# A change to a kernel

A Trainium2 kernel in Tile. Each change is traced through the code before it is run; then its result is given, and at the end why.

## The inputs

From the reference program:

~~~python
D_MODEL = 1024
BATCH = 1
SEQ = 256
DEPTH = 2
N_EVEN = (DEPTH + 1) // 2
N_ODD = DEPTH // 2
D_FF = 2816
RMS_EPS = 1e-6
MIX_WIDTH = D_MODEL
GMLP_WIDTH = MIX_WIDTH // 2
GMLP_GROUPS = 4
GMLP_GROUP_DIM = GMLP_WIDTH // GMLP_GROUPS
GMLP_CHUNK = 128
MOBA_WIDTH = MIX_WIDTH - GMLP_WIDTH
MOBA_HEAD_DIM = 128
MOBA_HEADS = MOBA_WIDTH // MOBA_HEAD_DIM
MOBA_BLOCK = 256
MOBA_TOPK = 3
MOBA_Q_CHUNK = 64
ROPE_THETA = 500000.0
ROT_DIM = MOBA_HEAD_DIM // 4
HYB_IN_WIDTH = 2 * GMLP_WIDTH + 3 * MOBA_WIDTH
CONV_WIDTH = 3
CONV_DIM = D_MODEL
NEG_INF = -1e30
kernel_name = 'hybrid_gmlp_moba_shortconv_macaron'
_drawn_inputs = setup_inputs
def setup_inputs(seed: int = 0) -> dict:
    key = jax.random.key(seed)
    ks = jax.random.split(key, 16)
    def nrm(k, shape, fan_in):
        return jax.random.normal(k, shape, jnp.float32) * (fan_in ** -0.5)
    def gain(k, shape):
        return 1.0 + 0.02 * jax.random.normal(k, shape, jnp.float32)
    return {
        'x': jax.random.normal(ks[0], (BATCH, SEQ, D_MODEL), jnp.float32),
        'positions': jnp.broadcast_to(jnp.arange(SEQ, dtype=jnp.int32)[None, :], (BATCH, SEQ)),
        'ffn_norm': gain(ks[1], (DEPTH, 2, D_MODEL)),
        'ffn_w_gate': nrm(ks[2], (DEPTH, 2, D_MODEL, D_FF), D_MODEL),
        'ffn_w_up': nrm(ks[3], (DEPTH, 2, D_MODEL, D_FF), D_MODEL),
        'ffn_w_down': nrm(ks[4], (DEPTH, 2, D_FF, D_MODEL), D_FF),
        'mix_norm': gain(ks[5], (DEPTH, D_MODEL)),
        'hyb_w_in': nrm(ks[6], (N_EVEN, D_MODEL, HYB_IN_WIDTH), D_MODEL),
        'gmlp_v_norm': gain(ks[7], (N_EVEN, GMLP_WIDTH)),
        'gmlp_w_s': nrm(ks[8], (N_EVEN, GMLP_GROUPS, GMLP_CHUNK, GMLP_CHUNK), GMLP_CHUNK),
        'gmlp_b_s': 1.0 + 0.1 * jax.random.normal(ks[9], (N_EVEN, GMLP_GROUPS, GMLP_CHUNK), jnp.float32),
        'hyb_w_out': nrm(ks[10], (N_EVEN, MIX_WIDTH, D_MODEL), MIX_WIDTH),
        'conv_w_in': nrm(ks[11], (N_ODD, D_MODEL, 3 * CONV_DIM), D_MODEL),
        'conv_w': nrm(ks[12], (N_ODD, CONV_WIDTH, CONV_DIM), CONV_WIDTH),
        'conv_w_out': nrm(ks[13], (N_ODD, CONV_DIM, D_MODEL), CONV_DIM),
        'final_norm': gain(ks[14], (D_MODEL,)),
    }
def setup_inputs(seed=0):
    import zlib
    import numpy as np
    out = dict(_drawn_inputs(seed))
    spreads = {}
    factors = {'ffn_norm': 2.903, 'gmlp_v_norm': 24.603, 'final_norm': 8.257, 'gmlp_b_s': 3.157}
    for name, (base, spread) in spreads.items():
        noise = np.random.default_rng([zlib.crc32(name.encode()), seed]).standard_normal(out[name].shape)
        drawn = base * np.exp(spread * noise) if base else spread * noise
        out[name] = jnp.asarray(drawn.astype(out[name].dtype))
    for name, factor in factors.items():
        out[name] = (out[name] * factor).astype(out[name].dtype)
    return out
~~~

## The kernel

This version passes the check below. Parts that the changes do not touch are left out, as marked.

~~~python
import math
from contextlib import ExitStack
import numpy as np
import concourse.bass as bass
import concourse.tile as tile
from concourse import mybir
from concourse._compat import with_exitstack
F32 = mybir.dt.float32
FR = mybir.dt.float32r
I32 = mybir.dt.int32
AF = mybir.ActivationFunctionType
ALU = mybir.AluOpType
AX = mybir.AxisListType
PSUM = bass.MemoryType.PSUM
P = 128
S = 256
NT = S // P
D = 1024
KB = D // P
FF = 2816
FB = FF // P
EPS = 1e-6
H = 4
HD = 128
HALF = 16
NEG = -1e30
RAW_BUFS = 5
HI_BUFS = 4
LO_BUFS = 4
AHEAD = 3
ORDER = "nnsnsnsnssnsnsnsnsnssnsssn"
class Item:
    def __init__(self, loads, split, sums=(), drop=None):
        self.loads, self.sums, self.split = loads, sums, split
        self.drop = [split] if drop is None else drop
class Weights:
    def __init__(self, nc, pool, items):
        self.nc, self.pool, self.items = nc, pool, items
        self.src = [load for item in items for load in item.loads]
        self.loaded = self.summed = self.highs = self.lows = self.used = 0
        self.raw, self.parts, self.queue = {}, {}, []
        self.free = [f"raw{i}" for i in range(RAW_BUFS)]
    def load_piece(self, i, s, e):
        name, src = self.src[i]
        if name not in self.raw:
            tag = self.free.pop(0)
            self.raw[name] = self.pool.tile(list(src.shape), F32, tag=tag, bufs=1, name="raw"), tag
            self.loaded = i + 1
        self.nc.sync.dma_start(self.raw[name][0][:, s:e], src[:, s:e])
    def load(self):
        while self.loaded < len(self.src) and self.free:
            self.load_piece(self.loaded, 0, self.src[self.loaded][1].shape[1])
    def tile(self, i):
        return self.raw[self.items[i].split][0]
    def part(self, i, tag):
        parts = self.parts.setdefault(i, {})
        if tag not in parts:
            parts[tag] = self.pool.tile(list(self.tile(i).shape), FR, tag=tag,
                                        bufs=HI_BUFS if tag == "whi" else LO_BUFS, name=f"{tag}{i}")
        return parts[tag]
    def sums(self, n):
        while self.summed < min(len(self.items), n):
            for dst, x, y, op in self.items[self.summed].sums:
                self.nc.vector.tensor_tensor(self.raw[dst][0], self.raw[x][0], self.raw[y][0], op=op)
            self.summed += 1
    def high(self, i, s, e):
        self.nc.scalar.activation(self.part(i, "whi")[:, s:e], self.tile(i)[:, s:e], AF.Copy)
        self.highs = i + 1
    def low(self, i, s, e):
        hi, lo, raw = self.part(i, "whi"), self.part(i, "wlo"), self.tile(i)
        self.nc.vector.tensor_tensor(lo[:, s:e], raw[:, s:e], hi[:, s:e].bitcast(F32), op=ALU.subtract)
        self.lows = i + 1
        if e == raw.shape[1]:
            for name in self.items[i].drop:
                self.free.append(self.raw.pop(name)[1])
            self.load()
    def afterwards(self, fn):
        self.queue.append(fn)
    def catch_up(self):
        n = min(len(self.items), self.used + AHEAD)
        while self.highs < n:
            self.sums(self.highs + 1)
            self.high(self.highs, 0, self.tile(self.highs).shape[1])
        self.flush(min(len(self.items), self.used + AHEAD - 1))
        self.sums(self.used + AHEAD + 1)
    def flush(self, n=None):
        while self.lows < (self.highs if n is None else n):
            self.low(self.lows, 0, self.tile(self.lows).shape[1])
        queue, self.queue = self.queue, []
        for fn in queue:
            fn()
    def next(self, later=False):
        i = self.used
        self.used += 1
        if not later:
            self.catch_up()
        parts = self.parts.pop(i)
        return parts["whi"], parts["wlo"]
@with_exitstack
def block_kernel(ctx: ExitStack, tc: tile.TileContext, a, out):
    nc = tc.nc
    const = ctx.enter_context(tc.tile_pool(name="const", bufs=1))
    wpool = ctx.enter_context(tc.tile_pool(name="w", bufs=1))
    act = ctx.enter_context(tc.tile_pool(name="act", bufs=1))
    psum = ctx.enter_context(tc.tile_pool(name="psum", bufs=1, space=PSUM))
    ctx.enter_context(tc.manual_schedule())
    turns = {"ps": 0, "m": 0}
    def ps(i=None):
        if i is None:
            i = turns["ps"] = (turns["ps"] + 1) % 3
        return psum.tile([P, 2, 512], F32, tag=f"ps{i}", bufs=1, name="ps")
    def misc(i=None):
        if i is None:
            i = turns["m"] = (turns["m"] + 1) % 2
        return psum.tile([P, 512], F32, tag=f"m{i}", bufs=1, name="misc")
    def cols(w):
        return w.rearrange("(kb p) c -> p kb c", p=P)
    names = iter(range(1 << 20))
    def chunk(src):
        name = next(names)
        return Item([(name, src)], name)
    def plain_unit(g, u, c):
        for k in range(0, KB, 4):
            for w in (g, u):
                yield chunk(w[:, k:k + 4, c])
    def sum_unit(g, u, c):
        b11, b12, b21, b22 = (next(names) for _ in range(4))
        lo, hi = slice(0, 4), slice(4, 8)
        yield Item([(b11, u[:, lo, c])], b11, drop=[])
        yield Item([(b12, g[:, lo, c])], b11, [(b11, b11, b12, ALU.subtract)], drop=[])
        yield Item([(b22, g[:, hi, c])], b11, [(b11, b11, b22, ALU.subtract)], drop=[])
        yield Item([], b22, drop=[])
        yield Item([], b12, [(b12, b12, b22, ALU.add)], drop=[b12, b22])
        yield Item([(b21, u[:, hi, c])], b21, drop=[])
        yield Item([], b11, [(b11, b11, b21, ALU.add)], drop=[b11, b21])
    def unit_cols(j):
        return slice(256 + j * 512, 256 + (j + 1) * 512)
    def ffn_items(l, s, natural):
        g, u, d = (cols(a[n][l, s]) for n in ("ffn_w_gate", "ffn_w_up", "ffn_w_down"))
        yield chunk(g[:, :, :256])
        yield chunk(u[:, :, :256])
        plain = (i for j in (0, 2, 4) for i in plain_unit(g, u, unit_cols(j)))
        sums = (i for j in (1, 3) for i in sum_unit(g, u, unit_cols(j)))
        for c in ORDER:
            yield next(plain if c == "n" else sums)
        if natural:
            for c in range(2):
                for f in range(0, FB, 4):
                    yield chunk(d[:, f:min(f + 4, FB), c * 512:(c + 1) * 512])
        else:
            for dp in range(KB // 2):
                for f in range(0, FB, 8):
                    yield chunk(d[:, f:min(f + 8, FB), dp * 256:(dp + 1) * 256])
    def all_items():
        yield from ffn_items(0, 0, False)
        w = cols(a["hyb_w_in"][0])
        u = 0
        for c in (2, 3, 1, None, 4, None):
            if c is None:
                yield chunk(w[:, :, u * 256:(u + 1) * 256])
                u += 1
            else:
                for k in range(0, KB, 4):
                    yield chunk(w[:, k:k + 4, c * 512:(c + 1) * 512])
        w = cols(a["hyb_w_out"][0])
        for c in range(4):
# ... lines 167 to 177 left out
    W = Weights(nc, wpool, list(all_items()))
    ident = const.tile([P, P], F32, name="ident")
# ... lines 180 to 182 left out
    ones = const.tile([P, P], F32, name="ones")
    nc.vector.memset(ones, 1.0)
    causal = const.tile([P, NT * P], F32, name="causal")
# ... lines 186 to 188 left out
    warm = const.tile([P, 1], F32, name="warm")
    gains = {}
    def gain_rows(dma, sources):
        rows = act.tile([P, P], F32, tag="rows", bufs=2, name="rows")
        nc.vector.memset(rows, 0.0)
        r0 = 0
        for _, v in sources:
            dma.dma_start(rows[r0:r0 + v.shape[0]], v)
            r0 += v.shape[0]
        def columns():
            m = misc(1)
            nc.tensor.transpose(m[:, :P], rows, ident)
            g = const.tile([P, r0], F32, name=f"gains_{sources[0][0]}")
            nc.vector.tensor_copy(g, m[:, :r0])
            c = 0
            for name, v in sources:
                gains[name] = g[:, c:c + v.shape[0]]
                c += v.shape[0]
        return columns
    def gain(name, i):
        return gains[name][:, i:i + 1]
    def mm_t(dst, w, x, start, stop):
        whi, wlo = w
        nc.tensor.matmul(dst, whi, x, start=start, stop=False, skip_group_check=True)
        nc.tensor.matmul(dst[:, :S], wlo, x[:, :S], start=False, stop=stop, skip_group_check=True)
    def mm_run(dst, ws, xs, start, stop):
        n = len(xs)
        for k in range(0, n, 2):
            for i in (k, k + 1):
                nc.tensor.matmul(dst, ws[i][0], xs[i], start=start and i == 0, stop=False, skip_group_check=True)
            for i in (k, k + 1):
                nc.tensor.matmul(dst[:, :S], ws[i][1], xs[i][:, :S], start=False, stop=stop and i == n - 1,
                                 skip_group_check=True)
    def mm_s(dst, w, x, start, stop):
        whi, wlo = w
        nc.tensor.matmul(dst[:, :S], whi, x[:, :S], start=start, stop=False, skip_group_check=True)
        nc.tensor.matmul(dst[:, :S], whi, x[:, S:], start=False, stop=False, skip_group_check=True)
        nc.tensor.matmul(dst[:, :S], wlo, x[:, :S], start=False, stop=stop, skip_group_check=True)
    def mm_n(dst, x, w, start, stop):
        (whi, wlo), (xhi, xlo) = w, x
        nc.tensor.matmul(dst, xhi, whi, start=start, stop=False, skip_group_check=True)
        nc.tensor.matmul(dst, xhi, wlo, start=False, stop=False, skip_group_check=True)
        nc.tensor.matmul(dst, xlo, whi, start=False, stop=stop, skip_group_check=True)
    def rsqrt(dst, src, scale, bias=EPS):
        n = src.shape[-1]
        def tmp(name, dtype=F32):
            return act.tile([P, n], dtype, tag=f"rs_{name}{n}", bufs=1, name=f"rs_{name}")
        v, h, q, z = tmp("v"), tmp("h", I32), tmp("q"), tmp("z")
        nc.vector.tensor_scalar(v, src, scale, bias, op0=ALU.mult, op1=ALU.add)
# ... lines 238 to 248 left out
    def rsqrt_root(dst, src, scale, bias):
        v, q, y = (act.tile([P, 1], F32, tag=f"rr_{name}", bufs=1, name=f"rr_{name}") for name in "vqy")
        nc.scalar.activation(y, src, AF.Sqrt, scale=scale, bias=bias)
        nc.vector.tensor_scalar(v, src, scale, bias, op0=ALU.mult, op1=ALU.add)
        nc.vector.reciprocal(y, y)
        nc.vector.scalar_tensor_tensor(q, y, -0.5, y, op0=ALU.mult, op1=ALU.mult)
        nc.vector.tensor_tensor(q, q, v, op=ALU.mult)
        nc.vector.scalar_tensor_tensor(dst, q, 1.5, y, op0=ALU.add, op1=ALU.mult)
    def half(t, b):
        return t[:, b * S:(b + 1) * S]
    xT = [const.tile([P, 2 * S], F32, name=f"xT{c}") for c in range(KB // 2)]
    class Norm:
        def __init__(self, gain_of):
            self.gain_of = gain_of
            self.x = [None] * KB
            self.acc = act.tile([P, 2 * S], F32, tag="acc", bufs=1, name="acc")
            self.sums = self.rstd = self.rbc = None
        def parts(self, c, src):
            for b in range(2):
                d = 2 * c + b
                self.x[d] = act.tile([P, 2 * S], FR, tag=f"x{d}", name=f"x{d}")
                nc.scalar.activation(half(self.x[d], 0), half(src, b), AF.Copy, scale=self.gain_of(d))
            for b in range(2):
                d = 2 * c + b
                hi, lo = half(self.x[d], 0), half(self.x[d], 1)
                nc.vector.scalar_tensor_tensor(lo, half(src, b), self.gain_of(d), hi.bitcast(F32),
                                               op0=ALU.mult, op1=ALU.subtract)
        def squares(self, c):
            if c == 0:
                nc.scalar.activation(self.acc, xT[c], AF.Square)
            else:
                sq = act.tile([P, 2 * S], F32, tag="sq", bufs=2, name="sq")
                nc.scalar.activation(sq, xT[c], AF.Square)
                nc.vector.tensor_tensor(self.acc, self.acc, sq, op=ALU.add)
            if c == KB // 2 - 1:
                self.sums = act.tile([P, S], F32, tag="sums", bufs=1, name="sums")
                nc.vector.tensor_tensor(self.sums, half(self.acc, 0), half(self.acc, 1), op=ALU.add)
        def column(self):
            m = misc()
            for t in range(NT):
                nc.tensor.matmul(m[:, t:t + 1], self.sums[:, t * P:(t + 1) * P], ones[:, :1], start=True, stop=True)
            self.rstd = act.tile([P, NT], F32, tag="rstd", bufs=1, name="rstd")
            rsqrt(self.rstd, m[:, :NT], 1.0 / D)
            self.diag = act.tile([P, NT, P], F32, tag="sums", bufs=1, name="diag")
            for t in range(NT):
                nc.vector.tensor_scalar(self.diag[:, t], ident, self.rstd[:, t:t + 1], None, op0=ALU.mult)
        def broadcast(self):
            m = misc()
            nc.tensor.matmul(m[:, :S], ones, self.diag.rearrange("p t i -> p (t i)"), start=True, stop=True)
            self.rbc = act.tile([P, 1, S], F32, tag="rbc", bufs=1, name="rbc")
            nc.scalar.activation(self.rbc[:, 0], m[:, :S], AF.Copy)
            self.rbc2 = self.rbc.to_broadcast([P, 2, S])
    def residual(norm, y, scale):
        for c in y:
            for b in range(2):
                nc.vector.scalar_tensor_tensor(pair(xT[c]), y[c][:, :, b * S:(b + 1) * S], scale, pair(xT[c]),
                                               op0=ALU.mult, op1=ALU.add)
        for c in y:
            norm.parts(c, xT[c])
    def pair(t):
        return t.rearrange("p (b s) -> p b s", b=2)
    def big(name, dtype=F32):
        return act.tile([P, 2, 512], dtype, tag="h", bufs=11, name=name)
    def split(src, j, late=False):
        x = big(f"hx{j}", FR)
        hi, lo = x[:, :, :S], x[:, :, S:]
        nc.scalar.activation(hi, pair(src), AF.Copy)
        def low():
            nc.vector.tensor_tensor(lo, pair(src), hi.bitcast(F32), op=ALU.subtract)
        if late:
            W.afterwards(low)
        else:
            low()
        return [x[:, b] for b in range(2)]
    def copied(p, tag):
        r = act.tile([P, 2 * S], F32, tag=tag, bufs=2, name=tag)
        nc.scalar.activation(pair(r), p, AF.Copy)
        return r
    def added(p, tag):
        r = copied(p[:, :, S:], tag)
        nc.vector.tensor_tensor(pair(r), pair(r), p[:, :, :S], op=ALU.add)
        return r
    def by_token(x, row, tag):
        r = x if len(x.shape) == 2 else act.tile([P, 2 * S], F32, tag=tag, bufs=2, name=tag)
        nc.vector.tensor_tensor(pair(r), pair(x) if len(x.shape) == 2 else x, row.to_broadcast([P, 2, S]),
                                op=ALU.mult)
        return r
    def wcol(w, k, c):
        return w[0][:, k, c * P:(c + 1) * P], w[1][:, k, c * P:(c + 1) * P]
    def t_step(tiles, k, x, start, stop, mm=mm_t):
        for w, p in tiles:
            for b in range(2):
                mm(p[:, b], wcol(w, k, b), x, start, stop)
    def open_pairs(xs, order=range(KB), mm=mm_t):
        tiles = [(W.next(later=i > 0), ps()) for i in range(2)]
        W.flush(W.used + 1)
        order = list(order)
        for k in order:
            t_step(tiles, k, xs[k], k == order[0], k == order[-1], mm)
        return [p for _, p in tiles]
    def t_pair(xs, mid=None, mm=None, p=None):
        w, p = W.next(), p or ps()
        for b in range(2):
            if b and mid is not None:
                mid()
            if mm is None:
                mm_run(p[:, b], [wcol(w, k, b) for k in range(len(xs))], xs, True, True)
                continue
            for k in range(len(xs)):
                mm(p[:, b], wcol(w, k, b), xs[k], k == 0, k == len(xs) - 1)
        return p
    def out_projection(h, norm, order):
        ys = open_pairs(h, order)
        W.catch_up()
        residual(norm, dict(enumerate(ys)), 1.0)
        done = range(2)
        for c in range(2, KB // 2):
            y = t_pair(h)
            for d in done:
                norm.squares(d)
            residual(norm, {c: y}, 1.0)
            done = [c]
        norm.squares(c)
    class Sums:
        def __init__(self, norm):
            self.norm, self.parts = norm, []
        def gained(self):
            self.xg = [big(f"xg{k}").rearrange("p a (b s) -> p (a b) s", b=2) for k in range(2)]
            for d in range(KB):
                nc.scalar.activation(self.xg[d // 4][:, d % 4], half(xT[d // 2], d % 2), AF.Copy,
                                     scale=self.norm.gain_of(d))
            self.tmp = [big(f"xs{i}") for i in range(2)]
        def x(self, t, k):
            return self.xg[k][:, :, t * P:(t + 1) * P]
        def make(self, i):
            f = [self.tmp[j // 2][:, j % 2].rearrange("p (b i) -> p b i", b=4) for j in range(4)]
            if i == 0:
                nc.vector.tensor_tensor(f[0], self.x(1, 1), self.x(1, 0), op=ALU.subtract)
            elif i == 1:
                nc.vector.scalar_tensor_tensor(f[1], f[0], -1.0, self.x(0, 0), op0=ALU.mult, op1=ALU.subtract)
            elif i == 2:
                nc.vector.tensor_tensor(f[2], self.x(0, 1), f[1], op=ALU.add)
            else:
                nc.vector.tensor_tensor(f[3], self.x(1, 0), self.x(0, 0), op=ALU.subtract)
            r = big(f"xp{i}", FR)
            src = self.tmp[i // 2][:, i % 2]
            nc.scalar.activation(r[:, 0], src, AF.Copy)
            nc.vector.tensor_tensor(r[:, 1], src, r[:, 0].bitcast(F32), op=ALU.subtract)
            self.parts.append([[r[:, j, k * P:(k + 1) * P] for j in range(2)] for k in range(4)])
    room = {}
    def ffn(norm, nxt, hooks=None, opened=None, squares=None):
        h = [None] * FB
        later = []
        def run_later():
            fn = later.pop(0) if later else None
            if fn is not None:
                fn()
        def gated(g, u):
            s, v = (by_token(x, norm.rbc, tag) for x, tag in ((g, "ev_g"), (u, "ev_u")))
            nc.scalar.activation(s, s, AF.Silu)
            nc.vector.tensor_tensor(v, s, v, op=ALU.mult)
            h[:2] = split(v, 0, True)
        def turned(v, f, n):
            def turn(q):
                m = misc(1)
                for b in range(2):
                    for t in range(NT):
                        o = (2 * q + b) * P
                        nc.tensor.transpose(m[:, b * S + t * P:b * S + (t + 1) * P], v[t][:, o:o + P], ident)
                h[f + 2 * q:f + 2 * q + 2] = split(m, f + 2 * q)
            later.extend([None] * n + [lambda: turn(0)] + [None] * (2 - n) + [lambda: turn(1)])
        def x_at(t, d):
            return tuple(half(norm.x[d], j)[:, t * P:(t + 1) * P] for j in range(2))
        def times(u, t, dst, src):
            nc.vector.scalar_tensor_tensor(dst, u, norm.rstd[:, t:t + 1], src, op0=ALU.mult, op1=ALU.mult)
        def silu(dst, g, t):
            nc.scalar.activation(dst, g, AF.Silu, scale=norm.rstd[:, t:t + 1])
        def plain(f):
            p, s = [None, None], []
            for i in range(2):
                for j in range(2):
                    w = W.next()
                    if i == 0:
                        p[j] = ps((last + 2 * j) % 3)
                    for kk in range(4):
                        for t in range(NT):
                            mm_n(p[j][:, t], x_at(t, 4 * i + kk), (w[0][:, kk], w[1][:, kk]), i + kk == 0, i + kk == 4)
                    if i and j == 0:
                        for t in range(NT):
                            s.append(act.tile([P, 512], F32, tag="ev_g", bufs=2, name="s"))
                            silu(s[t], p[0][:, t], t)
                    if i and j == 1:
                        v = [act.tile([P, 512], F32, tag="ev_u", bufs=2, name="v") for t in range(NT)]
                        for t in range(NT):
                            times(p[1][:, t], t, v[t], s[t])
                        turned(v, f, 1)
                    yield
        def summed(f):
            p, b = ps((last + 1) % 3), misc(0)
            a, c = p[:, 0], p[:, 1]
            if "sums" not in room:
                room["sums"] = act.tile([P, 4, 512], F32, tag="xn", bufs=1, name="r")
            p1, s0, s1 = (room["sums"][:, i] for i in range(3))
            def product(dst, x, first, last):
                w = W.next()
                for kk in range(4):
                    mm_n(dst, x(kk), (w[0][:, kk], w[1][:, kk]), first and kk == 0, last and kk == 3)
            def add(dst, x, y):
                nc.vector.tensor_tensor(dst, x, y, op=ALU.add)
            product(a, lambda k: x_at(0, k), True, True)
            nc.scalar.activation(p1, a, AF.Copy)
            yield
            product(c, lambda k: xs.parts[0][k], True, True)
            add(s1, p1, c)
            yield
            product(b, lambda k: xs.parts[1][k], True, True)
            add(s0, p1, b)
            yield
            product(c, lambda k: xs.parts[2][k], False, True)
            add(s0, s0, c)
            silu(s0, s0, 0)
            yield
            product(b, lambda k: xs.parts[3][k], False, True)
            add(s1, s1, b)
            silu(s1, s1, 1)
            yield
            product(a, lambda k: x_at(0, 4 + k), False, True)
            times(a, 0, s0, s0)
            yield
            product(b, lambda k: x_at(1, 4 + k), False, True)
            add(p1, p1, b)
            times(p1, 1, s1, s1)
            turned([s0, s1], f, 2)
            yield
        last = turns["ps"]
        xs = Sums(norm)
        pairs = opened or open_pairs(norm.x)
        if not opened:
            xs.gained()
            xs.make(0)
            xs.make(1)
        g0, u0 = (added(p, tag) for p, tag in zip(pairs, ("ev_g", "ev_u")))
        W.catch_up()
        turns["ps"] = (last + 2) % 3
        steps = {"n": (i for j in (0, 2, 4) for i in plain(2 + 4 * j)),
                 "s": (i for j in (1, 3) for i in summed(2 + 4 * j))}
        def first():
            gated(g0, u0)
        if opened:
            head = {0: [squares, xs.gained], 1: [norm.column, lambda: xs.make(0)], 2: [norm.broadcast, first],
                    3: [lambda: xs.make(1)]}
        else:
            head = {0: [norm.column], 1: [norm.broadcast], 2: [first]}
        head[5], head[6] = [lambda: xs.make(2)], [lambda: xs.make(3)]
        for i, kind in enumerate(ORDER):
            next(steps[kind])
            run_later()
            for fn in head.get(i, ()):
                fn()
            if hooks and i in hooks:
                hooks[i]()
        later[:] = [fn for fn in later if fn is not None]
        if nxt is None:
            return h, run_later
        for c in range(KB // 2):
            y = ps()
            for f0 in range(0, FB, 8):
                w = W.next()
                for b in range(2):
                    run_later()
                    n = min(8, FB - f0)
                    mm_run(y[:, b], [wcol(w, i, b) for i in range(n)], h[f0:f0 + n], f0 == 0, f0 + n == FB)
            residual(nxt, {c: y}, 0.5)
            nxt.squares(c)
        return None
    small = {}
    def load_small():
        small["turn"] = gain_rows(nc.sync, [
            ("mix", a["mix_norm"].rearrange("l (b p) -> (l b) p", p=P)),
            ("vn", a["gmlp_v_norm"].rearrange("l (b p) -> (l b) p", p=P)),
            ("cw", a["conv_w"].rearrange("l i (b p) -> (l i b) p", p=P))])
        pos = small["pos"] = const.tile([P, NT], I32, name="pos_i")
        nc.sync.dma_start(pos, a["positions"][0].rearrange("(t p) -> p t", p=P))
        invf = small["invf"] = const.tile([P, HALF], F32, name="invf")
        nc.sync.dma_start(invf, bass.AP(tensor=a["inv_freq"].tensor, offset=a["inv_freq"].offset,
                                        ap=[[0, P], [1, HALF]]))
        w_s = small["w"] = act.tile([P, H, P], F32, tag="sq", bufs=2, name="w_s")
        nc.sync.dma_start(w_s, a["gmlp_w_s"][0].rearrange("g t s -> t g s"))
        b_bc = small["b"] = act.tile([P, H, P], F32, tag="z", bufs=2, name="b_bc")
# ... lines 538 to 541 left out
    def v3(x):
        return x.rearrange("p (t i) -> p t i", t=NT)
    def angles():
        n = NT * HALF
        def tmp(name):
            return const.tile([P, n], F32, name=name)
        posf = const.tile([P, NT, 1], F32, name="posf")
# ... lines 549 to 570 left out
    def sines():
        ang, ng = small["ang"]
        sn, cs = (const.tile([P, NT * HALF], F32, name=name) for name in ("sin1", "cos1"))
        nc.scalar.activation(sn, ang, AF.Sin)
        nc.scalar.activation(cs, ng, AF.Sin)
        small["sc"] = sn, cs
    def tables():
        sn, cs = small["sc"]
        cc = const.tile([P, NT, 1, 2, HALF], F32, name="cos2")
        ss = const.tile([P, NT, 1, 2, HALF], F32, name="sin2")
        for j in range(2):
            nc.vector.tensor_copy(cc[:, :, 0, j], v3(cs))
        nc.vector.tensor_scalar(ss[:, :, 0, 0], v3(sn), -1.0, None, op0=ALU.mult)
        nc.vector.tensor_copy(ss[:, :, 0, 1], v3(sn))
        small["rot"] = cc, ss
    def turn_small():
        wp = misc(1)
        for g in range(H):
            nc.tensor.transpose(wp[:, g * P:(g + 1) * P], small["w"][:, g], ident)
        w_t = small["wt"] = act.tile([P, H, P], F32, tag="z", bufs=2, name="w_t")
        nc.scalar.activation(w_t.rearrange("p g t -> p (g t)"), wp, AF.Copy)
    turn = gain_rows(nc.scalar, [("ffn", a["ffn_norm"].rearrange("l s (b p) -> (l s b) p", p=P))])
    nc.scalar.activation(warm, ones[:, :1], AF.Silu)
    xin = act.tile([P, NT, D], F32, tag="xn", bufs=1, name="xin")
    x_src = a["x"][0].rearrange("(t p) d -> p t d", p=P)
    def load_x(c):
        nc.sync.dma_start(xin[:, :, c * S:(c + 1) * S], x_src[:, :, c * S:(c + 1) * S])
    load_x(0)
    for c in range(KB // 2):
        W.load_piece(0, 2 * c, 2 * c + 2)
        for j in ((1,), (2, 3), (), ())[c]:
            load_x(j)
        W.load_piece(1, 2 * c, 2 * c + 2)
    W.load_piece(2, 0, 4)
    m = misc()
    for _ in range(6):
        nc.tensor.matmul(m[:, :P], ones, ones, start=True, stop=True)
    turn()
    norm = Norm(lambda d: gain("ffn", d))
    turned = []
    def turn_x(c, p):
        for b in range(2):
            for t in range(NT):
                nc.tensor.transpose(p[:, b * S + t * P:b * S + (t + 1) * P],
                                    xin[:, t, (2 * c + b) * P:(2 * c + b + 1) * P], ident)
        turned.append(p)
    def prepare(c):
        s, e = 2 * c, 2 * c + 2
        W.high(0, s, e)
        W.low(0, s, e)
        norm.parts(c, turned[c])
        W.high(1, s, e)
        W.low(1, s, e)
    for c in range(2):
        turn_x(c, misc())
        prepare(c)
    opened = [(tuple(W.part(i, tag) for tag in ("whi", "wlo")), ps()) for i in range(2)]
    for k in range(KB):
        t_step(opened, k, norm.x[k], k == 0, k == KB - 1)
        if k == 1:
            p = ps()
            for c in range(2, KB // 2):
                turn_x(c, p[:, c - 2])
            for c in range(2, KB // 2):
                prepare(c)
    for _ in opened:
        W.next(later=True)
    for c in (2, 3):
        nc.vector.tensor_copy(xT[c], turned[c])
    W.high(2, 0, 4)
    W.low(2, 0, 4)
    for c in (0, 1):
        nc.scalar.activation(xT[c], turned[c], AF.Copy)
    def squares():
        for c in range(KB // 2):
            norm.squares(c)
    def start_hybrid():
        sines()
        turn_small()
    nxt = Norm(lambda d: gain("mix", d))
    ffn(norm, nxt, {8: load_small, 13: angles, 21: lambda: small["turn"](), 22: start_hybrid, 23: tables}, [p for _, p in opened], squares)
    norm = nxt
    last = turns["ps"]
    def hps(i):
        turns["ps"] = (last + 1 + i) % 3
        return ps(turns["ps"])
    def project(i, mid=None):
        p = hps(i)
        for c in range(2):
            w = W.next()
            for kk in range(4):
                k = 4 * c + kk
                for t in range(NT):
                    mm_n(p[:, t], tuple(half(norm.x[k], j)[:, t * P:(t + 1) * P] for j in range(2)),
                         (w[0][:, kk], w[1][:, kk]), k == 0, k == KB - 1)
            if c == 0 and mid is not None:
                mid()
        return p
    def scaled(p, name, func=AF.Copy):
        r = big(name)
        for t in range(NT):
            nc.scalar.activation(r[:, t], p[:, t], func, scale=norm.rstd[:, t:t + 1])
        return [r[:, t] for t in range(NT)]
    def rotary(xs):
        cc, ss = small["rot"]
        for t, x in enumerate(xs):
            v = x.rearrange("p (h e) -> p h e", h=H)
            rot = v[:, :, :2 * HALF].rearrange("p h (j i) -> p h j i", j=2)
            ta = act.tile([P, H, 2, HALF], F32, tag="rot_a", bufs=2, name="rot_a")
            tb = act.tile([P, H, 2, HALF], F32, tag="rot_b", bufs=2, name="rot_b")
            nc.vector.tensor_tensor(ta, rot, cc[:, t].to_broadcast([P, H, 2, HALF]), op=ALU.mult)
            for j in range(2):
                nc.vector.tensor_tensor(tb[:, :, j], rot[:, :, 1 - j], ss[:, t, :, j].to_broadcast([P, H, HALF]),
                                        op=ALU.mult)
            nc.vector.tensor_tensor(rot, ta, tb, op=ALU.add)
    def heads_t(xs, name, i):
        r, p = big(name), hps(i)
        for t, x in enumerate(xs):
            for h in range(H):
                nc.tensor.transpose(p[:, t, h * P:(h + 1) * P], x[:, h * P:(h + 1) * P], ident)
        for t in range(NT):
            nc.scalar.activation(r[:, t], p[:, t], AF.Copy)
        return [r[:, t] for t in range(NT)]
# ... lines 694 to 696 left out
    def take_q():
        state["q"] = scaled(q_ps, "q")
        rotary(state["q"])
    k_ps = project(1, take_q)
    norm.broadcast()
    def take_k():
        state["k"] = scaled(k_ps, "k")
        rotary(state["k"])
        state["qt"] = heads_t(state["q"], "qT", 0)
# ... lines 706 to 708 left out
    ssq = act.tile([P, NT], F32, tag="ssq", name="ssq")
    for t in range(NT):
        junk = act.tile([P, 512], F32, tag="ev_g", bufs=2, name="junk")
# ... lines 712 to 714 left out
    def scores():
# ... lines 716 to 725 left out
        for pr, sp, t, n in ((pr0[:, 0], s0p, 0, 4), (pr1[:, 0], s1p[:, 0], 1, 2), (pr1[:, 1], s1p[:, 1], 1, 2)):
# ... lines 727 to 730 left out
            mx = act.tile([P, H], F32, tag="mx", bufs=3, name="mx")
            sm = act.tile([P, H], F32, tag="sm", bufs=3, name="sm")
# ... lines 733 to 738 left out
        r2 = act.tile([P, NT], F32, tag="vrstd", name="vrstd")
# ... lines 740 to 742 left out
    def normalize():
        for t, n, pr, sm in groups:
            nc.vector.reciprocal(sm[:, :n], sm[:, :n])
            nc.vector.tensor_tensor(pr, pr, sm[:, :n, None].to_broadcast([P, n, (t + 1) * P]), op=ALU.mult)
    def gate(p):
        u = act.tile([P, 2 * S], F32, tag="ev_u", bufs=2, name="u")
        nc.vector.tensor_tensor(pair(u), p[:, :, :S], norm.rbc2, op=ALU.mult)
        nc.scalar.activation(u, u, AF.Gelu_apprx_tanh)
        return u
    def gated(c, u):
        nc.vector.tensor_tensor(mixed[c], mixed[c], u, op=ALU.mult)
        return split(mixed[c], f"c{c}")
    u_ps = t_pair(norm.x, scores, mm_s, hps(0))
    u0 = gate(u_ps)
# ... lines 757 to 796 left out
    def attend():
        o_ps = [misc(), misc()]
        for c in range(2):
            p = o_ps[c]
            for b in range(2):
                h = 2 * c + b
                hs = slice(h * P, (h + 1) * P)
                nc.tensor.matmul(half(p, b), v_sb[0][:, hs], pt_a[c][:, b], start=True, stop=False)
                nc.tensor.matmul(p[:, b * S + P:(b + 1) * S], v_sb[1][:, hs], pt_b[:, h], start=False, stop=True)
        for c in range(2):
            heads.extend(split(o_ps[c], f"c{c + 2}"))
    def mix_and_attend():
        mix()
        attend()
# ... lines 811 to 813 left out
    nxt = Norm(lambda d: gain("ffn", KB + d))
    out_projection(cat, nxt, (0, 1, 4, 5, 6, 7, 2, 3))
    norm = nxt
    nxt = Norm(lambda d: gain("ffn", 2 * KB + d))
    ffn(norm, nxt)
    norm = nxt
    nxt = Norm(lambda d: gain("mix", KB + d))
    ffn(norm, nxt)
    norm = nxt
    conv = []
    def convolve(c, cp, xp, r2):
        z = act.tile([P, 2, S + 2], F32, tag="z", bufs=2, name="z")
# ... lines 826 to 836 left out
        nc.vector.tensor_tensor(pair(y), pair(y), norm.rbc2, op=ALU.mult)
        return y
    def conv_pair():
        return t_pair(norm.x, mm=mm_s)[:, :, :S]
    first = []
# ... lines 842 to 850 left out
    r2bc = act.tile([P, S], F32, tag="sums", bufs=1, name="r2bc")[:, None, :]
    nc.vector.tensor_tensor(r2bc, norm.rbc, norm.rbc, op=ALU.mult)
# ... lines 853 to 862 left out
    nxt = Norm(lambda d: gain("ffn", 3 * KB + d))
    out_projection(conv, nxt, range(KB))
    norm = nxt
    g_bc = [act.tile([P, 512], F32, tag="z", bufs=2, name=f"g_bc{c}") for c in range(2)]
    def load_final():
        for c in range(2):
            nc.sync.dma_start(g_bc[c], bass.AP(tensor=a["final_norm"].tensor,
                                               offset=a["final_norm"].offset + c * 512, ap=[[0, P], [1, 512]]))
    def back():
        for c in range(2):
            p2 = ps(1 + c)
            for t in range(NT):
                p = p2[:, t]
                for j in range(4):
                    src = xT[2 * c + j // 2][:, (j % 2) * S + t * P:(j % 2) * S + (t + 1) * P]
                    nc.tensor.transpose(p[:, j * P:(j + 1) * P], src, ident)
            for t in range(NT):
                p = p2[:, t]
                nc.vector.tensor_copy(xn[:, t, c * 512:(c + 1) * 512], p)
    h, run_later = ffn(norm, None, {8: load_final})
    xn = act.tile([P, NT, D], F32, tag="xn", bufs=1, name="xn")
    def down(y, w, f0, fs, t, lo, hi):
        ts_ = slice(t * P, (t + 1) * P)
        for f in fs:
            mm_n(y, tuple(half(h[f], j)[:, ts_] for j in range(2)), (w[0][:, f - f0, lo:hi], w[1][:, f - f0, lo:hi]),
                 f == 0, f == FB - 1)
    def finish(y, t, lo, hi, part):
        o = xn[:, t, lo:hi]
        nc.vector.scalar_tensor_tensor(o, y, 0.5, o, op0=ALU.mult, op1=ALU.add)
        junk = act.tile([P, 512], F32, tag="ev_g", bufs=2, name="junk")
        nc.scalar.activation(junk[:, :hi - lo], o, AF.Square, accum_out=part)
    def gained(t, lo, hi):
        nc.vector.tensor_tensor(xn[:, t, lo:hi], xn[:, t, lo:hi], g_bc[lo // 512][:, lo % 512:(hi - 1) % 512 + 1], op=ALU.mult)
    sums = [act.tile([P, 4], F32, tag="ssq_f", bufs=2, name=f"ssq_f{t}") for t in range(NT)]
    base = [act.tile([P, 1], F32, tag="base", bufs=2, name=f"base{t}") for t in range(NT)]
    rf = [act.tile([P, 1], F32, tag="rfin", bufs=2, name=f"rfin{t}") for t in range(NT)]
    blocks = [range(f, min(f + 4, FB)) for f in range(0, FB, 4)]
    p0 = ps(0)
# ... lines 901 to 920 left out
    last = [(fs, W.next()) for fs in blocks[3:]]
    for t in range(NT):
        for j, (y, lo, hi) in enumerate(y1[t]):
# ... lines 924 to 931 left out
            else:
                rsqrt_root(rf[t], sums[t][:, 1 + j:2 + j], 1.0 / D, base[t])
                o = act.tile([P, 512], F32, tag="sq", bufs=2, name="out_a")
                nc.scalar.activation(o, xn[:, t, :512], AF.Copy, scale=rf[t])
                nc.sync.dma_start(out[0, t * P:(t + 1) * P, :512], o)
                o = act.tile([P, 512], F32, tag="ev_u", bufs=2, name="out_b")
# ... lines 938 to 942 left out
_INS = ["x", "positions", "ffn_norm", "ffn_w_gate", "ffn_w_up", "ffn_w_down", "mix_norm", "hyb_w_in", "gmlp_v_norm",
        "gmlp_w_s", "gmlp_b_s", "hyb_w_out", "conv_w_in", "conv_w", "conv_w_out", "final_norm"]
def kernel(**inputs):
# ... lines 946 to 949 left out
    def give(name, v):
        arrays[f"in_{name}"] = v
        args[name] = nc.dram_tensor(f"in_{name}", v.shape, mybir.dt.from_np(v.dtype), kind="ExternalInput").ap()
# ... lines 953 to 955 left out
    out = nc.dram_tensor("out", (1, S, D), F32, kind="ExternalOutput").ap()
# ... lines 957 to 961 left out
~~~

## The check

Each version is built for the chip and then run in the instruction-level simulator with its race detector on. The run must end, and the outputs must be finite and agree with the reference within bounds. A version can fail by a data race, a semaphore race, a deadlock, NaN or inf, wrong values, a read of memory that it has not written, or a refusal by the build. The simulator fills memory that was never written with NaN and refuses most reads of bytes that still belong to an earlier tile. Tile gives a tile its slot at its first write; tiles of one tag take their slots in the order in which the code first writes them, while other ready work may be reordered; a deadlock over slots is found when the kernel is built. The race detector takes semaphore waits and drains, with what follows from them, as order. Queue order serves between TensorE's matmuls and transposes, except in the row-tile case below; on another engine it does not order a compute instruction's write after an earlier compute instruction's read, whatever the distance. It also counts as data races, when nothing orders them, two engines on one PSUM bank and 32-partition quadrant, reads included; two matmuls from different row tiles of one tiling mode into one bank and quadrant; and two Pool instructions in which different Q7 cores both read or both write the same 16 partitions, the cores being counted from each operand's start partition. A wait on an engine's compute instruction covers its earlier compute instructions. Most reads of SBUF or PSUM bytes last written under another tensor's name are refused, padding included.

## Change 1, to the kernel above

~~~diff
--- before.py
+++ after.py
@@ -28,7 +28,8 @@
 HI_BUFS = 4
 LO_BUFS = 4
 AHEAD = 3
-ORDER = "nnsnsnsnssnsnsnsnsnssnsssn"
+ORDERS = {"first": ((0, 1, 2, 4), (3,), "nnnsnnsnnsnnsnnsnnsnnsn"),
+          "other": ((0, 2, 4), (1, 3), "nnsnsnsnssnsnsnsnsnssnsssn")}
 class Item:
     def __init__(self, loads, split, sums=(), drop=None):
         self.loads, self.sums, self.split = loads, sums, split
@@ -44,12 +45,16 @@
         name, src = self.src[i]
         if name not in self.raw:
             tag = self.free.pop(0)
-            self.raw[name] = self.pool.tile(list(src.shape), F32, tag=tag, bufs=1, name="raw"), tag
+            shape = [P, src[0].shape[1], sum(part.shape[2] for part in src)]
+            self.raw[name] = self.pool.tile(shape, F32, tag=tag, bufs=1, name="raw"), tag
             self.loaded = i + 1
-        self.nc.sync.dma_start(self.raw[name][0][:, s:e], src[:, s:e])
+        at = 0
+        for part in src:
+            self.nc.sync.dma_start(self.raw[name][0][:, s:e, at:at + part.shape[2]], part[:, s:e])
+            at += part.shape[2]
     def load(self):
         while self.loaded < len(self.src) and self.free:
-            self.load_piece(self.loaded, 0, self.src[self.loaded][1].shape[1])
+            self.load_piece(self.loaded, 0, self.src[self.loaded][1][0].shape[1])
     def tile(self, i):
         return self.raw[self.items[i].split][0]
     def part(self, i, tag):
@@ -116,7 +121,7 @@
     def cols(w):
         return w.rearrange("(kb p) c -> p kb c", p=P)
     names = iter(range(1 << 20))
-    def chunk(src):
+    def chunk(*src):
         name = next(names)
         return Item([(name, src)], name)
     def plain_unit(g, u, c):
@@ -126,23 +131,24 @@
     def sum_unit(g, u, c):
         b11, b12, b21, b22 = (next(names) for _ in range(4))
         lo, hi = slice(0, 4), slice(4, 8)
-        yield Item([(b11, u[:, lo, c])], b11, drop=[])
-        yield Item([(b12, g[:, lo, c])], b11, [(b11, b11, b12, ALU.subtract)], drop=[])
-        yield Item([(b22, g[:, hi, c])], b11, [(b11, b11, b22, ALU.subtract)], drop=[])
+        yield Item([(b11, [u[:, lo, c]])], b11, drop=[])
+        yield Item([(b12, [g[:, lo, c]])], b11, [(b11, b11, b12, ALU.subtract)], drop=[])
+        yield Item([(b22, [g[:, hi, c]])], b11, [(b11, b11, b22, ALU.subtract)], drop=[])
         yield Item([], b22, drop=[])
         yield Item([], b12, [(b12, b12, b22, ALU.add)], drop=[b12, b22])
-        yield Item([(b21, u[:, hi, c])], b21, drop=[])
+        yield Item([(b21, [u[:, hi, c]])], b21, drop=[])
         yield Item([], b11, [(b11, b11, b21, ALU.add)], drop=[b11, b21])
     def unit_cols(j):
         return slice(256 + j * 512, 256 + (j + 1) * 512)
     def ffn_items(l, s, natural):
         g, u, d = (cols(a[n][l, s]) for n in ("ffn_w_gate", "ffn_w_up", "ffn_w_down"))
-        yield chunk(g[:, :, :256])
-        yield chunk(u[:, :, :256])
-        plain = (i for j in (0, 2, 4) for i in plain_unit(g, u, unit_cols(j)))
-        sums = (i for j in (1, 3) for i in sum_unit(g, u, unit_cols(j)))
-        for c in ORDER:
-            yield next(plain if c == "n" else sums)
+        for k in range(0, KB, 4):
+            yield chunk(g[:, k:k + 4, :256], u[:, k:k + 4, :256])
+        plain, summed, order = ORDERS["other" if l or s else "first"]
+        steps = {"n": (i for j in plain for i in plain_unit(g, u, unit_cols(j))),
+                 "s": (i for j in summed for i in sum_unit(g, u, unit_cols(j)))}
+        for c in order:
+            yield next(steps[c])
         if natural:
             for c in range(2):
                 for f in range(0, FB, 4):
@@ -298,6 +304,11 @@
             self.rbc = act.tile([P, 1, S], F32, tag="rbc", bufs=1, name="rbc")
             nc.scalar.activation(self.rbc[:, 0], m[:, :S], AF.Copy)
             self.rbc2 = self.rbc.to_broadcast([P, 2, S])
+    def x_at(norm, t, d):
+        return tuple(half(norm.x[d], j)[:, t * P:(t + 1) * P] for j in range(2))
+    def opening(norm, p, k, w):
+        for t in range(NT):
+            mm_n(p[:, t], x_at(norm, t, k), (w[0][:, k % 4], w[1][:, k % 4]), k == 0, k == KB - 1)
     def residual(norm, y, scale):
         for c in y:
             for b in range(2):
@@ -347,7 +358,7 @@
             t_step(tiles, k, xs[k], k == order[0], k == order[-1], mm)
         return [p for _, p in tiles]
     def t_pair(xs, mid=None, mm=None, p=None):
-        w, p = W.next(), p or ps()
+        w, p = W.next(), ps() if p is None else p
         for b in range(2):
             if b and mid is not None:
                 mid()
@@ -398,27 +409,20 @@
     room = {}
     def ffn(norm, nxt, hooks=None, opened=None, squares=None):
         h = [None] * FB
-        later = []
+        later, free = [], [0]
         def run_later():
             fn = later.pop(0) if later else None
             if fn is not None:
                 fn()
-        def gated(g, u):
-            s, v = (by_token(x, norm.rbc, tag) for x, tag in ((g, "ev_g"), (u, "ev_u")))
-            nc.scalar.activation(s, s, AF.Silu)
-            nc.vector.tensor_tensor(v, s, v, op=ALU.mult)
-            h[:2] = split(v, 0, True)
+        def turn(v, f, q, m):
+            for b in range(2):
+                for t in range(NT):
+                    o = (2 * q + b) * P
+                    nc.tensor.transpose(m[:, b * S + t * P:b * S + (t + 1) * P], v[t][:, o:o + P], ident)
+            h[f:f + 2] = split(m, f)
         def turned(v, f, n):
-            def turn(q):
-                m = misc(1)
-                for b in range(2):
-                    for t in range(NT):
-                        o = (2 * q + b) * P
-                        nc.tensor.transpose(m[:, b * S + t * P:b * S + (t + 1) * P], v[t][:, o:o + P], ident)
-                h[f + 2 * q:f + 2 * q + 2] = split(m, f + 2 * q)
-            later.extend([None] * n + [lambda: turn(0)] + [None] * (2 - n) + [lambda: turn(1)])
-        def x_at(t, d):
-            return tuple(half(norm.x[d], j)[:, t * P:(t + 1) * P] for j in range(2))
+            fns = [lambda q=q: turn(v, f + 2 * q, q, misc(1 - q * free[0])) for q in range(2)]
+            later.extend([None] * n + fns[:1] + [None] * (2 - n) + fns[1:])
         def times(u, t, dst, src):
             nc.vector.scalar_tensor_tensor(dst, u, norm.rstd[:, t:t + 1], src, op0=ALU.mult, op1=ALU.mult)
         def silu(dst, g, t):
@@ -429,10 +433,10 @@
                 for j in range(2):
                     w = W.next()
                     if i == 0:
-                        p[j] = ps((last + 2 * j) % 3)
+                        p[j] = ps((last + 2 + j) % 3)
                     for kk in range(4):
                         for t in range(NT):
-                            mm_n(p[j][:, t], x_at(t, 4 * i + kk), (w[0][:, kk], w[1][:, kk]), i + kk == 0, i + kk == 4)
+                            mm_n(p[j][:, t], x_at(norm, t, 4 * i + kk), (w[0][:, kk], w[1][:, kk]), i + kk == 0, i + kk == 4)
                     if i and j == 0:
                         for t in range(NT):
                             s.append(act.tile([P, 512], F32, tag="ev_g", bufs=2, name="s"))
@@ -455,7 +459,7 @@
                     mm_n(dst, x(kk), (w[0][:, kk], w[1][:, kk]), first and kk == 0, last and kk == 3)
             def add(dst, x, y):
                 nc.vector.tensor_tensor(dst, x, y, op=ALU.add)
-            product(a, lambda k: x_at(0, k), True, True)
+            product(a, lambda k: x_at(norm, 0, k), True, True)
             nc.scalar.activation(p1, a, AF.Copy)
             yield
             product(c, lambda k: xs.parts[0][k], True, True)
@@ -472,42 +476,57 @@
             add(s1, s1, b)
             silu(s1, s1, 1)
             yield
-            product(a, lambda k: x_at(0, 4 + k), False, True)
+            product(a, lambda k: x_at(norm, 0, 4 + k), False, True)
             times(a, 0, s0, s0)
             yield
-            product(b, lambda k: x_at(1, 4 + k), False, True)
+            product(b, lambda k: x_at(norm, 1, 4 + k), False, True)
             add(p1, p1, b)
             times(p1, 1, s1, s1)
             turned([s0, s1], f, 2)
             yield
-        last = turns["ps"]
+        last = (turns["ps"] + (1 if opened is not None else 0)) % 3
         xs = Sums(norm)
-        pairs = opened or open_pairs(norm.x)
-        if not opened:
+        if opened is not None:
+            p0 = opened
+        else:
+            p0 = ps()
+            for k in range(KB):
+                if k % 4 == 0:
+                    w = W.next(later=k > 0)
+                opening(norm, p0, k, w)
+            W.flush(W.used + 2)
             xs.gained()
             xs.make(0)
+            norm.column()
             xs.make(1)
-        g0, u0 = (added(p, tag) for p, tag in zip(pairs, ("ev_g", "ev_u")))
-        W.catch_up()
-        turns["ps"] = (last + 2) % 3
-        steps = {"n": (i for j in (0, 2, 4) for i in plain(2 + 4 * j)),
-                 "s": (i for j in (1, 3) for i in summed(2 + 4 * j))}
         def first():
-            gated(g0, u0)
-        if opened:
-            head = {0: [squares, xs.gained], 1: [norm.column, lambda: xs.make(0)], 2: [norm.broadcast, first],
-                    3: [lambda: xs.make(1)]}
+            s = act.tile([P, NT, S], F32, tag="ev_g", bufs=2, name="s")
+            v = act.tile([P, NT, S], F32, tag="ev_u", bufs=2, name="v")
+            for t in range(NT):
+                silu(s[:, t], p0[:, t, :S], t)
+            for t in range(NT):
+                times(p0[:, t, S:], t, v[:, t], s[:, t])
+            later.extend([None] * (opened is None) + [lambda: turn([v[:, t] for t in range(NT)], 0, 0, misc(1))])
+        if opened is not None:
+            head = {0: [squares, xs.gained], 1: [norm.column, lambda: xs.make(0)], 2: [first], 3: [lambda: xs.make(1)]}
         else:
-            head = {0: [norm.column], 1: [norm.broadcast], 2: [first]}
+            W.catch_up()
+            head = {0: [first]}
         head[5], head[6] = [lambda: xs.make(2)], [lambda: xs.make(3)]
-        for i, kind in enumerate(ORDER):
+        turns["ps"] = (last + 1) % 3
+        plain_units, sum_units, order = ORDERS["first" if opened is not None else "other"]
+        steps = {"n": (i for j in plain_units for i in plain(2 + 4 * j)),
+                 "s": (i for j in sum_units for i in summed(2 + 4 * j))}
+        for i, kind in enumerate(order):
             next(steps[kind])
             run_later()
             for fn in head.get(i, ()):
                 fn()
             if hooks and i in hooks:
                 hooks[i]()
-        later[:] = [fn for fn in later if fn is not None]
+        rest = [fn for fn in later if fn is not None]
+        later[:] = [None, lambda: [fn() for fn in rest[:-2]]] + rest[-2:]
+        free[0] = 1
         if nxt is None:
             return h, run_later
         for c in range(KB // 2):
@@ -597,10 +616,9 @@
         nc.sync.dma_start(xin[:, :, c * S:(c + 1) * S], x_src[:, :, c * S:(c + 1) * S])
     load_x(0)
     for c in range(KB // 2):
-        W.load_piece(0, 2 * c, 2 * c + 2)
+        W.load_piece(c // 2, 2 * (c % 2), 2 * (c % 2) + 2)
         for j in ((1,), (2, 3), (), ())[c]:
             load_x(j)
-        W.load_piece(1, 2 * c, 2 * c + 2)
     W.load_piece(2, 0, 4)
     m = misc()
     for _ in range(6):
@@ -615,25 +633,25 @@
                                     xin[:, t, (2 * c + b) * P:(2 * c + b + 1) * P], ident)
         turned.append(p)
     def prepare(c):
-        s, e = 2 * c, 2 * c + 2
-        W.high(0, s, e)
-        W.low(0, s, e)
+        i, s = c // 2, 2 * (c % 2)
+        W.high(i, s, s + 2)
+        W.low(i, s, s + 2)
         norm.parts(c, turned[c])
-        W.high(1, s, e)
-        W.low(1, s, e)
     for c in range(2):
         turn_x(c, misc())
         prepare(c)
-    opened = [(tuple(W.part(i, tag) for tag in ("whi", "wlo")), ps()) for i in range(2)]
+    opened = ps()
+    p = ps()
+    for c in range(2, KB // 2):
+        turn_x(c, p[:, c - 2])
     for k in range(KB):
-        t_step(opened, k, norm.x[k], k == 0, k == KB - 1)
+        if k in (0, 4):
+            w = [W.part(k // 4, tag) for tag in ("whi", "wlo")]
+        opening(norm, opened, k, w)
         if k == 1:
-            p = ps()
-            for c in range(2, KB // 2):
-                turn_x(c, p[:, c - 2])
             for c in range(2, KB // 2):
                 prepare(c)
-    for _ in opened:
+    for _ in range(2):
         W.next(later=True)
     for c in (2, 3):
         nc.vector.tensor_copy(xT[c], turned[c])
@@ -648,7 +666,7 @@
         sines()
         turn_small()
     nxt = Norm(lambda d: gain("mix", d))
-    ffn(norm, nxt, {8: load_small, 13: angles, 21: lambda: small["turn"](), 22: start_hybrid, 23: tables}, [p for _, p in opened], squares)
+    ffn(norm, nxt, {4: load_small, 12: angles, 14: lambda: small["turn"](), 20: start_hybrid, 21: tables}, opened, squares)
     norm = nxt
     last = turns["ps"]
     def hps(i):
~~~

### Trace

1. The diff in order.
- `ORDERS` replaces `ORDER`. "first" has plain units 0, 1, 2, 4 and summed unit 3; "other" keeps the old string.
- `load_piece` takes a tuple of sources and fills column ranges of one `raw` tile.
- `chunk(*src)`, `sum_unit` lists and `ffn_items` make two opening items of [128, 4, 512], g beside u.
- `x_at` and `opening` are new at kernel level, and `t_pair` tests `p is None`.
- In `ffn`: `turn`/`turned` pick `misc(1 - q * free[0])`; plain banks are `last + 2`, `last + 3`; the opening is token-major in one `ps` tile; `first` takes one `ev_g` and one `ev_u` tile; `broadcast` goes; the `later` tail is regrouped.
- The prologue uses `i, s = c // 2, 2 * (c % 2)`, transposes c = 2, 3 before the opening matmuls, and the hooks move.

2. Loads. For item 0, `shape = [P, src[0].shape[1], sum(...)]` gives [128, 4, 512], 8 KiB, the size of every other raw tile. g lands in columns 0..255 and u in 256..511. A one-source item yields its own shape. Both column ranges are written before `high` reads them. Some of `all_items` is left out; the printed calls all go through `chunk`.

3. Prologue bookkeeping. `prepare(0)` and `prepare(1)` cover rows 0..2 and 2..4 of item 0; at e = 4 `low` drops raw 0 and loads. `load_piece(2, 0, 4)` has already set `loaded` to 3, so items 3, 4, 5 load. Lows 1 and 2 then load 6 and 7. Five slots hold 3, 4, 5 (b11), 6, 7. Both part pairs exist when `W.next(later=True)` pops items 0 and 1.

4. Does "first" starve the weight queue? It has 16 n and 7 s, matching 4×4 chunks and 7 sum items. At the first `W.next()`, used = 3: highs 3, 4, 5 are loaded; lows 3, 4 free two slots for 8 (b12) and 9. At used = 5, `sums(9)` runs `b11 - b12` after low 5, with both raws present. While b11, b12, b22 are held, at most two n tiles are live, five in all. This is sufficient, and `whi` holds four items as `HI_BUFS` allows.

5. Opening PSUM. Turns give `opened` = ps1 and the transposes ps2. In `opening`, bank t starts at k = 0 and stops at k = 7, and each t has its own bank. `last` = (2 + 1) % 3 = 0, so plain takes ps2 and ps0 and summed takes ps1. The first s is step 3, after `first()` at step 2 has issued its reads of `p0`. Those bank assignments are sound.

6. Tag `h`, 11 slots, under "first". xg0, xg1, xs0, xp0 exist by step 1; hx0 and xp1 at step 3; hx2, xs1 and xp2 at step 5, with xs0 ending there; xp3 at step 6 makes nine, then xg and xs1 end. The xp tiles end at steps 6, 9, 12, 15, and the eleven h tiles fit afterwards. Under "other" the worst counts are nine midway and eleven at the end.

7. Tag `ev_g`, `bufs=2`, under "first". Step 0 is i = 0, j = 0 of `plain(2)`; step 1 is i = 0, j = 1; step 2 is i = 1, j = 0, because the string begins "nnn". The branch `if i and j == 0` therefore runs inside `next(steps[kind])` at step 2 and does, twice, `s.append(act.tile([P, 512], F32, tag="ev_g", bufs=2, name="s"))` with `silu(s[t], p[0][:, t], t)`. Its `norm.rstd` exists, since `norm.column` ran in head 1. Both `ev_g` slots are now taken. Their last reader is `times(p[1][:, t], t, v[t], s[t])` at i = 1, j = 1, which is the fourth n: step 4.

8. What asks for `ev_g` between steps 2 and 4? `for fn in head.get(i, ())` comes after `next`, and head is `2: [first]`. So after step 2's silus, `first()` creates `s = act.tile([P, NT, S], F32, tag="ev_g", bufs=2, name="s")` and writes it with `silu(s[:, t], p0[:, t, :S], t)`. This is a third tile of a two-slot tag; it needs a release that only step 4's `times` can give.

9. Can step 4's `times` run first? It writes `v[t]`, tag `ev_u`. The code writes `first`'s `v` before the plain unit's `v`, and tiles of one tag are first written in code order. `first`'s `v` is produced by `times(p0[:, t, S:], t, v[:, t], s[:, t])`, which reads the blocked `s`. The loop is: `first` s waits for plain `times`; plain `times` waits its turn behind `first` v; `first` v waits for `first` s. Independently, both `times` are VectorE instructions, and the Trainium skill states that VectorE's queue is strict FIFO, so the later one cannot pass the earlier. Reordering other ready work does not break the cycle.

10. Why "other" does not show this: there `head = {0: [first]}`, so `first` takes its tiles at step 0, whereas plain's silus come at step 3. The first `s` is then read out before the plain pair is written. In the old code `g0, u0` took their tiles before the loop, and "nnsn" put the third n after head 2. The new string moved the third n to index 2.

11. Remaining places. The tail `later` is [None, turns 14 and 16, turn 18, turn 20]; in the down loop the pair runs on the second call, before `h[8:16]` is read. `misc(0)` is free then, since summed's last read of `b` is over. The second call also carries the last read of `room["sums"]`, as before. The last projection's lines are partly left out, so its `misc` use is not judged. The hooks order load_small 4, angles 12, turn 14, start_hybrid 20, tables 21 is consistent with the printed code; `angles` and `load_small` are partly left out.

12. Weighing. Shapes, raw slots, `h` slots and PSUM banks hold up in the printed lines. The `ev_g` cycle in the first FFN has no schedule that avoids it, and such a slot deadlock is found at build time, before any value is computed. The forecast is a deadlock over the two `ev_g` slots at `first()` after step 2.

Verdict before the run: it deadlocks (chance of passing: 4 in 100).

### Result

The version deadlocked.

~~~text
DeadlockException: Deadlock detected!
Tile ps_400 (needed by I-409, InstMatmult from kernel.py::235) is waiting for a slot of tag 'ps1' of pool 'psum' (bufs=1); all of that tag's slots are held by ps_153.
Tile s_394 (needed by I-396, InstActivation from kernel.py::429) is waiting for a slot of tag 'ev_g' of pool 'act' (bufs=2); all of that tag's slots are held by s_390, s_392.
Tile raw_407 (needed by I-408, InstDMACopy from kernel.py::53) is waiting for a slot of tag 'raw2' of pool 'w' (bufs=1); all of that tag's slots are held by raw_237.
If the tiles on a line above must be live at the same time, raise bufs= for their tag or give some of them another tag.
  line 975, in kernel: with tile.TileContext(nc) as tc:
~~~

## Trying a fix

Steps 7 to 9 of the trace found this. s_394 is the tile of `first()`; the holders s_390 and s_392 are the plain unit's two silu tiles. The ps1 line (ps_400 behind ps_153, the `opened` tile) follows from it; the raw2 line (raw_407, raw_237) likely does too.

~~~diff
--- before.py
+++ after.py
@@ -509,5 +509,5 @@
             later.extend([None] * (opened is None) + [lambda: turn([v[:, t] for t in range(NT)], 0, 0, misc(1))])
         if opened is not None:
-            head = {0: [squares, xs.gained], 1: [norm.column, lambda: xs.make(0)], 2: [first], 3: [lambda: xs.make(1)]}
+            head = {0: [squares, xs.gained], 1: [norm.column, lambda: xs.make(0), first], 3: [lambda: xs.make(1)]}
         else:
             W.catch_up()
~~~

`first()` now follows `norm.column` at step 1, so its `ev_g` tile precedes the plain pair of step 2, and its own `times` frees that slot. Its `ev_u` tile still comes before step 4. The turn moves to step 2 on `misc(1)`, making hx0 the fifth `h` tile, well inside eleven. The remaining risk is a fault that the deadlock hid, chiefly the regrouped `later` tail, which takes `misc(0)` near left-out lines of the last projection. Chance of passing: 80 in 100.

The patched version passed the check.

The run confirms that asking for `first`'s tiles at step 1 clears the deadlock, and that no second fault that the check can find stood behind it, the regrouped `later` tail included; the patched version was not run on a chip. The patch cures the fault for the check and keeps the new order string and the token-major opening. It gives up only the later place of `first`, after step 2's products. Under "other", head 0 already places `first` before plain's silus, so nothing else needs mending.

## Why change 1 failed

The deciding rule comes from the section "The check": tiles of one tag are first written in the order in which the code writes them. A tile asked for third in a two-slot tag therefore needs a release that does not itself depend on that tile.

Before the change, the opening tiles `g0, u0` were taken before the loop, and the old string had its third n at index 3, after head 2. The opening had thus been read out before the plain unit asked for its pair.

On a chip. The build stops while the instructions are being ordered, so no program exists and nothing reaches a chip.

The trace in hindsight. The forecast of the deadlock was right, and by the real cause; steps 7 to 9 decided it. One detail is false, without effect: step 2 calls 8 KiB the size of every other raw tile, but the last chunk of a `d` column block is smaller ([128, 6, 256], or [128, 2, 512] where `natural` is set). Recounted and confirmed: 16 n and 7 s, `opened` in ps1, `last` = 0, raw slots holding 3 to 7, nine `h` tiles at step 6, eleven at the end.

Step 9's VectorE queue argument is about the order in which the chip runs issued instructions; the cycle at build time does not need it. The trace did not foresee the waits on `ps1` and `raw2`. Step 11 leaves the last projection's `misc` use open because lines are left out. The failing build settles nothing there; the patched version keeps that code and passed the check.

To carry over. When a step order string and deferred hooks are changed together, list for each tag the first write and last read by step number. Where a hook's tile is asked for while other tiles hold all the slots of its tag, check that the release of one of them does not depend on the hook's tile in any way, for example through data, through the order of first writes in another tag, or through the written order on an engine under `manual_schedule`.
